# A change to a kernel

A Trainium2 kernel in Tile. Each change is traced through the code before it is run; then its result is given, and at the end why.

## The inputs

From the reference program:

~~~python
D_MODEL = 1024
BATCH = 1
SEQ = 512
DEPTH = 2
DEC_BATCH = 1
DEC_SEQ = 512
PAST_LEN = 128
N_META = 16
N_MIXERS = 2
N_GDN_LAYERS = (DEPTH + 1) // 2
N_MLA_LAYERS = DEPTH // 2
NORM_EPS = 1e-6
GDN_HEADS = 8
GDN_DK = 128
GDN_DV = 256
GDN_CONV = 5
GDN_CHUNK = 64
GDN_QK_WIDTH = GDN_HEADS * GDN_DK
GDN_V_WIDTH = GDN_HEADS * GDN_DV
GDN_CONV_CH = 2 * GDN_QK_WIDTH + GDN_V_WIDTH
GDN_IN = GDN_CONV_CH + GDN_V_WIDTH + 4 * GDN_HEADS
MLA_HEADS = 16
MLA_Q_LORA = 512
MLA_KV_LORA = 256
MLA_NOPE = 128
MLA_ROPE = 64
MLA_DQK = MLA_NOPE + MLA_ROPE
MLA_DV = 128
MLA_V_WIDTH = MLA_HEADS * MLA_DV
MLA_IN = MLA_Q_LORA + MLA_KV_LORA + MLA_ROPE + MLA_V_WIDTH
ROPE_THETA = 10000.0
Q_BLOCK = 128
kernel_name = 'hybrid_gdn_mla_bidir_encoder'
_drawn_inputs = setup_inputs
def setup_inputs(seed: int = 0) -> dict:
    key = jax.random.key(seed)
    ks = jax.random.split(key, 20)
    f32 = jnp.float32
    def nrm(k, shape, scale):
        return jax.random.normal(k, shape, f32) * scale
    def gain(k, shape):
        return 1.0 + 0.02 * jax.random.normal(k, shape, f32)
    dt = jnp.exp(jax.random.uniform(ks[6], (N_GDN_LAYERS, 2, GDN_HEADS), f32,
                                    math.log(0.001), math.log(0.1)))
    dt_bias = dt + jnp.log(-jnp.expm1(-dt))
    a_log = jnp.log(jax.random.uniform(ks[5], (N_GDN_LAYERS, 2, GDN_HEADS), f32, 1.0, 16.0))
    return {
        'x_prompt': nrm(ks[0], (BATCH, SEQ, D_MODEL), 1.0),
        'x_sample': nrm(ks[1], (DEC_BATCH, DEC_SEQ, D_MODEL), 1.0),
        'meta_tokens': nrm(ks[2], (N_META, D_MODEL), 1.0),
        'ln_g': gain(ks[3], (DEPTH, D_MODEL)),
        'gdn_w_in': nrm(ks[4], (N_GDN_LAYERS, D_MODEL, GDN_IN), D_MODEL ** -0.5),
        'gdn_conv_w': nrm(ks[7], (N_GDN_LAYERS, GDN_CONV, GDN_CONV_CH), GDN_CONV ** -0.5),
        'gdn_a_log': a_log,
        'gdn_dt_bias': dt_bias,
        'gdn_o_norm_g': gain(ks[8], (N_GDN_LAYERS, GDN_DV)),
        'gdn_w_out': nrm(ks[9], (N_GDN_LAYERS, GDN_V_WIDTH, D_MODEL), GDN_V_WIDTH ** -0.5),
        'mla_w_in': nrm(ks[10], (N_MLA_LAYERS, D_MODEL, MLA_IN), D_MODEL ** -0.5),
        'mla_q_norm_g': gain(ks[11], (N_MLA_LAYERS, MLA_Q_LORA)),
        'mla_kv_norm_g': gain(ks[12], (N_MLA_LAYERS, MLA_KV_LORA)),
        'mla_w_uq': nrm(ks[13], (N_MLA_LAYERS, MLA_Q_LORA, MLA_HEADS * MLA_DQK), MLA_Q_LORA ** -0.5),
        'mla_w_ukv': nrm(ks[14], (N_MLA_LAYERS, MLA_KV_LORA, MLA_HEADS * (MLA_NOPE + MLA_DV)), MLA_KV_LORA ** -0.5),
        'mla_qk_q_g': gain(ks[15], (N_MLA_LAYERS, MLA_DQK)),
        'mla_qk_k_g': gain(ks[16], (N_MLA_LAYERS, MLA_DQK)),
        'mla_w_out': nrm(ks[17], (N_MLA_LAYERS, MLA_V_WIDTH, D_MODEL), MLA_V_WIDTH ** -0.5),
    }
def setup_inputs(seed=0):
    import zlib
    import numpy as np
    out = dict(_drawn_inputs(seed))
    spreads = {}
    factors = {'ln_g': 3.461,
     'gdn_o_norm_g': 5.683,
     'mla_q_norm_g': 8.0,
     'mla_kv_norm_g': 8.0,
     'mla_qk_q_g': 8.0,
     'mla_qk_k_g': 8.0}
    for name, (base, spread) in spreads.items():
        noise = np.random.default_rng([zlib.crc32(name.encode()), seed]).standard_normal(out[name].shape)
        drawn = base * np.exp(spread * noise) if base else spread * noise
        out[name] = __import__('jax').numpy.asarray(drawn.astype(out[name].dtype))
    for name, factor in factors.items():
        out[name] = (out[name] * factor).astype(out[name].dtype)
    return out
~~~

## The kernel

This version passes the check below. Parts that the changes do not touch are left out, as marked.

~~~python
from contextlib import ExitStack
import concourse.bass as bass
import concourse.tile as tile
from concourse import mybir
from concourse._compat import with_exitstack
F32 = mybir.dt.float32
F32R = mybir.dt.float32r
F16 = mybir.dt.float16
AF = mybir.ActivationFunctionType
ALU = mybir.AluOpType
AX = mybir.AxisListType
PSUM = bass.MemoryType.PSUM
DRAM = bass.MemoryType.DRAM
T = 528
NM = 16
EPS = 1e-6
KC = (0, 264)
class Trunk:
    def __init__(self, ctx, tc, ins, outs):
        self.tc, self.nc, self.ins, self.outs = tc, tc.nc, ins, outs
        self.ctx = ctx
        self.cn = ctx.enter_context(tc.tile_pool(name="cn", bufs=1))
        self.dr = ctx.enter_context(tc.tile_pool(name="dr", space=DRAM, bufs=1))
        self.sa = ctx.enter_context(tc.tile_pool(name="sa", bufs=1, reuse_waits="tile"))
        self.n = 0
        self.inner = None
        self.next_pool(self.BUFS1, self.PBUFS1)
    def next_pool(self, bufs, pbufs):
        if self.inner is not None:
            self.inner.close()
        self.inner = self.ctx.enter_context(ExitStack())
        self.BUFS, self.PBUFS = bufs, pbufs
        self.sb = self.inner.enter_context(self.tc.tile_pool(name="sb", bufs=1, reuse_waits="tile"))
        self.ps = self.inner.enter_context(self.tc.tile_pool(name="ps", space=PSUM, bufs=1, reuse_waits="tile"))
    BUFSA = dict(hnH=1, hnL=1, wraw=3, wh=3, wl=3, acc=4, raw=2)
    BUFS1 = dict(th=2, kq=3, kd0=3, kd1=3, kdm=3, kn=3, qe=4, bp=4, ssq=2, vt=2, zs=2, T1=2, X1=2, Xm=3,
                 D=3, B=2, atm=4, Dm=2, Q=2, oa=2, S0=2, S1=2, r=2, v=2, osq=2, y=2, ss=4, rs=4, sq=2, big=3,
                 beta=2, gg=2, gh=2, gl=2, ex=2, ne=2)
    BUFS2 = dict(sqH=2, sqL=2, kH=3, kL=3, qH=3, qL=3, kst=2, zs=2, qs=4, P=2, SQ0=2, SQ1=2, RL=2, mx=3, sm=3, PM=2)
    PBUFS2 = dict(pj=2, S=2, tr=1, x=1)
    PBUFS1 = dict(pj=2, tr=2, lv=1, ch0=1, ch1=1, po=1)
    def t(self, tag, shape, dt=F32):
        if tag in self.BUFSA:
            b = self.BUFSA[tag]
            return self.sa.tile(shape, dt, tag=tag, name=tag, bufs=b)
        b = self.BUFS.get(tag, 1)
        return self.sb.tile(shape, dt, tag=tag, name=tag, bufs=b)
    def keep(self, tag, shape, dt=F32):
        return self.cn.tile(shape, dt, tag=tag, name=tag, bufs=1)
    def p(self, tag, shape):
        b = self.PBUFS.get(tag, 1)
        return self.ps.tile(shape, F32, tag=tag, name=tag, bufs=b)
    def d(self, tag, shape, dt=F32):
        self.n += 1
        return self.dr.tile(shape, dt, tag=f"{tag}{self.n}", name=f"{tag}{self.n}")
    def mm3(self, out, a, b, first=True, last=True):
        (ah, al), (bh, bl) = a, b
        mm = self.nc.tensor.matmul
        mm(out, ah, bh, start=first, stop=False)
        mm(out, ah, bl, start=False, stop=False)
        mm(out, al, bh, start=False, stop=last)
    def sub(self, eng, out, a, hi):
        if hi.dtype == F32R:
            hi = hi.bitcast(F32)
        eng.tensor_tensor(out, a, hi, op=ALU.subtract)
    def rsqrt(self, out, a):
        n = a.shape[0]
        self.nc.gpsimd.tensor_tensor(out, a, self.mhalf[:n, 0:a.shape[1]], op=ALU.pow)
    def setup(self):
        nc, I = self.nc, self.ins
        G = nc.gpsimd
        ones = self.ones = self.keep("ones", [128, 128])
# ... lines 73 to 76 left out
        G.memset(self.eps, EPS)
        def sel(name, cm, step, base, op, keep=False):
            o = (self.keep if keep else self.t)(name, [128, 128])
            G.affine_select(o, ones, pattern=[[step, 128]], base=base, channel_multiplier=cm, compare_op=op, fill=0.0)
            return o
        self.ident = sel("ident", 1, -1, 0, ALU.is_equal, True)
# ... lines 83 to 99 left out
        G.affine_select(b16, b16, pattern=[[16, 8]], base=15, channel_multiplier=-1,
                        compare_op=ALU.is_ge, fill=0.0)
# ... lines 102 to 107 left out
        G.affine_select(self.i16, self.i16, pattern=[[1, 16], [-1, 16]], base=0, channel_multiplier=0,
                        compare_op=ALU.is_equal, fill=0.0)
# ... lines 110 to 120 left out
        def rows(ap, n):
            nonlocal row
            nc.sync.dma_start(cb[row:row + n], ap)
            row += n
# ... lines 125 to 142 left out
        self.cqg = vec[:, 162:166]
        self.ckvg = vec[:, 166:168]
        self.qkg = self.keep("qkg", [128, 1])
# ... lines 146 to 155 left out
        nc.vector.tensor_scalar(self.nea, self.nea, -1.0, None, op0=ALU.mult)
    def weights(self, parts, kt, width=128, hk=4):
        nc = self.nc
        res = []
        for k0 in range(0, kt, hk):
            raw = self.t("wraw", [128, hk, width])
            for off, ap in parts:
                w = ap.shape[1]
                nc.sync.dma_start(raw[:, :, off:off + w], ap[128 * k0:128 * (k0 + hk)].rearrange("(k p) c -> p k c", p=128))
            wh = self.t("wh", [128, hk, width], F32R)
            wl = self.t("wl", [128, hk, width], F32R)
            nc.scalar.copy(wh, raw)
            self.sub(nc.gpsimd, wl, raw, wh)
            for k in range(hk):
                res.append((wh[:, k], wl[:, k]))
        return res
    def project(self, w, rhs, kt, c0, n, tag="pj", m=128):
        ps = self.p(tag, [m, n])
        for k in range(kt):
            self.mm3(ps, w[k], (rhs[0][:, k, c0:c0 + n], rhs[1][:, k, c0:c0 + n]),
                     first=(k == 0), last=(k == kt - 1))
        return ps
    def tiles(self):
        return [(4, 0, NM)] + [(i, NM + 128 * i, 128) for i in range(4)]
    def load_x(self, s, i, n):
        xt = self.t("big", [128, 1024])
        src = self.ins["meta_tokens"] if i == 4 else self.ins["x_prompt" if s == 0 else "x_sample"][0, 128 * i:128 * i + 128]
        self.nc.sync.dma_start(xt[:n], src)
        return xt
    def l1_norm(self, s):
# ... lines 186 to 190 left out
        for i, c0, n in self.tiles():
# ... lines 192 to 205 left out
        return hh, hl
    def l1_gates(self, s, hn):
        nc = self.nc
        w = self.weights([(0, self.ins["gdn_w_in"][0, :, 6144:6176])], 8, 32)
        baT = self.t("acc", [32, T])
        for c0 in KC:
# ... lines 212 to 215 left out
        ps = self.p("tr", [128, 5, 32])
        for i, c0, n in self.tiles():
# ... lines 218 to 230 left out
        nc.scalar.activation(a, a, AF.Ln, bias=1.0)
# ... lines 232 to 258 left out
        return g
    def conv_silu(self, w, hn, u, acc):
        nc = self.nc
        raw = self.t("raw", [128, T + 4])
        nc.gpsimd.memset(raw[:, 0:2], 0.0)
        nc.gpsimd.memset(raw[:, T + 2:T + 4], 0.0)
        for c0 in KC:
# ... lines 266 to 271 left out
        nc.scalar.activation(th, acc, AF.Tanh, scale=0.5)
        nc.vector.scalar_tensor_tensor(acc, th, 1.0, acc, op0=ALU.add, op1=ALU.mult)
    def split(self, name, src, shape, eng=None):
        h = self.t(name + "H", shape, F32R)
        l = self.t(name + "L", shape, F32R)
        self.nc.scalar.copy(h, src)
        self.sub(eng or self.nc.vector, l, src, h)
        return h, l
    def gdn_front(self, s, h, hn, g):
        nc = self.nc
        V, A, G, PE = nc.vector, nc.scalar, nc.gpsimd, nc.tensor
        W = self.ins["gdn_w_in"][0]
# ... lines 284 to 306 left out
        ps = self.p("tr", [16, 2, 128])
# ... lines 308 to 314 left out
        kn = self.t("kn", [128, 5])
# ... lines 316 to 322 left out
        D = [Df[:, 0:4], Df[:, 4:8]]
# ... lines 324 to 341 left out
        ps = self.p("tr", [16, 2, 16])
# ... lines 343 to 347 left out
        V.tensor_tensor(Dm, Dm, self.mpair, op=ALU.mult)
        B = self.t("B", [128, 8, 128])
# ... lines 350 to 363 left out
        ps = self.p("tr", [16, 2, 16])
# ... lines 365 to 379 left out
        Y = self.t("Y", [66, 16, 16])
# ... lines 381 to 387 left out
        YT = self.t("Bs", [66, 16, 16])
# ... lines 389 to 406 left out
        return dict(s=s, h=h, hn=hn, g=g, kq=kq, kd=kd, kdm=kdm, kn=kn, qe=qe, bp=bp, at=at, atm=atm,
                    B=B, T1=T1, X1=X1, Xm=Xm)
    def gdn_inverse(self, u):
        nc = self.nc
        V, A, PE = nc.vector, nc.scalar, nc.tensor
# ... lines 412 to 424 left out
        Q = self.t("Q", [128, 8, 16])
# ... lines 426 to 442 left out
        Q = self.t("Q", [128, 8, 32])
# ... lines 444 to 459 left out
        Q = self.t("Q", [128, 4, 64])
        sides = ((0, slice(0, 64), slice(64, 128)), (1, slice(64, 128), slice(0, 64)))
# ... lines 462 to 470 left out
    def gdn_values(self, u):
        nc = self.nc
        V, A, PE = nc.vector, nc.scalar, nc.tensor
        W = self.ins["gdn_w_in"][0]
        h, hn, kn = u["h"], u["hn"], u["kn"]
        vt = u["vt"] = self.t("vt", [128, 5, 256])
        zs = u["zs"] = self.t("zs", [128, 2, T])
# ... lines 478 to 496 left out
    def gdn_scan(self, u, yd, pend):
        nc = self.nc
        V, A, PE = nc.vector, nc.scalar, nc.tensor
        h, g, kq, kd, kdm, qe, bp, at, atm, Xm, XF, vt, zs = (
            u[k] for k in ("h", "g", "kq", "kd", "kdm", "qe", "bp", "at", "atm", "Xm", "XF", "vt", "zs"))
# ... lines 502 to 523 left out
        S = [self.t("S%d" % d, [128, 256]) for d in range(2)]
# ... lines 525 to 563 left out
        return [lambda i=i: out(i) for i in (3, 4)]
    def out_transpose_x(self, s, hd):
        nc = self.nc
        for i, c0, n in self.tiles():
            xt = self.load_x(s, i, n)
            for g in range(2):
                ps = self.p("tr", [128, 4, n])
                for k in range(4):
                    nc.tensor.transpose(ps[:, k], xt[:n, (4 * g + k) * 128:(4 * g + k + 1) * 128], self.ident[:n, :n])
                ev = self.t("ev", [128, 4, n])
                nc.scalar.copy(ev, ps)
                nc.sync.dma_start(hd[4 * g:4 * g + 4, :, c0:c0 + n].rearrange("k p c -> p k c"), ev)
    def out_proj(self, yd, W, src, dst, q0, chunk, tags, finish=None):
        nc = self.nc
        ncol = T - q0
        for half in range(2):
            tH, tL = tags[half % len(tags)]
            yh = self.t(tH, [128, 8, T], F32R)
            yl = self.t(tL, [128, 8, T], F32R)
            for k in range(8):
                yt = self.t("acc", [128, T])
                nc.sync.dma_start(yt[:, 0:ncol], yd[8 * half + k])
                nc.scalar.copy(yh[:, k, 0:ncol], yt[:, 0:ncol])
                self.sub(nc.vector, yl[:, k, 0:ncol], yt[:, 0:ncol], yh[:, k, 0:ncol])
            for m in range(8):
                w = self.weights([(0, W[1024 * half:1024 * half + 1024, 128 * m:128 * m + 128])], 8)
                r = self.t("raw", [128, T + 4])
                nc.sync.dma_start(r[:, 0:ncol], src[m, :, q0:T] if half == 0 else dst[m])
                for c0 in range(0, ncol, chunk):
                    ps = self.project(w, (yh, yl), 8, c0, chunk)
                    nc.vector.tensor_tensor(r[:, c0:c0 + chunk], r[:, c0:c0 + chunk], ps, op=ALU.add)
                if half == 1 and finish is not None:
                    finish(m, r)
                else:
                    nc.sync.dma_start(dst[m], r[:, 0:ncol])
    def ln_rsqrt(self, x):
        self.nc.scalar.activation(x, x, AF.Ln)
        self.nc.scalar.activation(x, x, AF.Exp, scale=-0.5)
    def l2_setup(self, rc, rs):
        nc = self.nc
        self.rc = self.t("rc", [128, T])
        self.rs_ = self.t("rsn", [128, T])
        nc.sync.dma_start(self.rc, rc)
        nc.sync.dma_start(self.rs_, rs)
        self.ones_r = self.t("onesr", [128, 128], F32R)
        nc.vector.tensor_copy(self.ones_r, self.ones)
        self.pst = [self.t("pst%d" % i, [80, 512], F32R) for i in range(2)]
        self.vst = [self.t("vst%d" % i, [80, 256], F32R) for i in range(2)]
        for t in self.pst + self.vst:
            nc.gpsimd.memset(t.bitcast(F32), 0.0)
    def swap(self, dst, src, c):
        for a, b in ((0, 32), (32, 0), (64, 96), (96, 64)):
            self.nc.sync.dma_start(dst[a:a + 32, 0:c], src[b:b + 32, 0:c])
    def colsum(self, ps, hl, c0, n, first, last):
        mm = self.nc.tensor.matmul
        mm(ps, self.ones_r, hl[0][:, c0:c0 + n], start=first, stop=False)
        mm(ps, self.ones_r, hl[1][:, c0:c0 + n], start=False, stop=last)
    def l2_prep(self, s, hd):
        nc = self.nc
        V, A, G, PE = nc.vector, nc.scalar, nc.gpsimd, nc.tensor
        W = self.ins["mla_w_in"][0]
        pss = [self.p("pj", [128, 264]) for _ in KC]
# ... lines 626 to 633 left out
        rs = self.t("acc", [128, T])
        for c, c0 in enumerate(KC):
            V.tensor_scalar(rs[:, c0:c0 + 264], pss[c], 1.0 / 1024, EPS, op0=ALU.mult, op1=ALU.add)
        self.ln_rsqrt(rs)
        hh = self.t("h2H", [128, 8, T], F32R)
        hl = self.t("h2L", [128, 8, T], F32R)
        for k in range(8):
# ... lines 641 to 644 left out
            self.sub(V, hl[:, k], h1, hh[:, k])
        hn = (hh, hl)
        def lowrank(col, m, q0, chunk, g, scale, nm):
            ncol = T - q0
            oh = self.t(nm + "H", [128, m, ncol], F32R)
            ol = self.t(nm + "L", [128, m, ncol], F32R)
            chunks = range(0, ncol, chunk)
            pss = [self.p("x", [128, chunk]) for _ in chunks]
            for j in range(m):
                w = self.weights([(0, W[:, col + 128 * j:col + 128 * j + 128])], 8)
                for c, c0 in enumerate(chunks):
                    cs = slice(c0, c0 + chunk)
                    ps = self.project(w, hn, 8, q0 + c0, chunk)
                    A.copy(oh[:, j, cs], ps)
                    self.sub(V, ol[:, j, cs], ps, oh[:, j, cs])
                    sq = self.t("raw", [128, chunk])
                    A.activation(sq, ps, AF.Square)
                    self.colsum(pss[c], self.split("sq", sq, [128, chunk]), 0, chunk, j == 0, j == m - 1)
            rs = self.t("acc", [128, ncol])
            for c, c0 in enumerate(chunks):
                V.tensor_scalar(rs[:, c0:c0 + chunk], pss[c], scale, EPS, op0=ALU.mult, op1=ALU.add)
            self.ln_rsqrt(rs)
            for j in range(m):
                x = self.t("acc", [128, ncol])
                G.tensor_tensor(x, oh[:, j].bitcast(F32), ol[:, j].bitcast(F32), op=ALU.add)
                V.scalar_tensor_tensor(x, x, g[:, j:j + 1], rs, op0=ALU.mult, op1=ALU.mult)
                A.copy(oh[:, j], x)
                self.sub(V, ol[:, j], x, oh[:, j])
            return oh, ol
        ckv = lowrank(512, 2, 0, 264, self.ckvg, 1.0 / 256, "ckv")
        w = self.weights([(0, W[:, 768:832]), (64, W[:, 768:832])], 8)
        kpg = self.t("acc", [128, T])
        sqpe = self.t("sqpe", [64, T])
        for c0 in KC:
# ... lines 679 to 683 left out
        kpr = self.t("kpr", [128, T])
        V.tensor_tensor(kpr, kpg, self.rc, op=ALU.mult)
        V.tensor_tensor(sw, sw, self.rs_, op=ALU.mult)
        V.tensor_tensor(kpr, kpr, sw, op=ALU.add)
        cq = lowrank(0, 4, NM, 512, self.cqg, 1.0 / 512, "cq")
        return dict(hn=hn, ckv=ckv, cq=cq, kpr=kpr, sqpe=sqpe)
    def l2_pair(self, s, hp, c, yd):
        nc = self.nc
        V, A, G, PE = nc.vector, nc.scalar, nc.gpsimd, nc.tensor
        UQ, UKV, W = self.ins["mla_w_uq"][0], self.ins["mla_w_ukv"][0], self.ins["mla_w_in"][0]
        hs = (2 * hp, 2 * hp + 1)
        cq, ckv, hn = c["cq"], c["ckv"], c["hn"]
        rs = self.t("rs2", [128, 2, T])
        sides = [(slice(64 * j, 64 * j + 64), slice(64 - 64 * j, 128 - 64 * j)) for j in range(2)]
        w = self.weights([(64 * j, UQ[:, 192 * h + 128:192 * h + 192]) for j, h in enumerate(hs)], 4)
        ps = self.project(w, cq, 4, 0, 512)
        qg = self.t("qg", [128, 512])
        A.activation(qg, ps, AF.Copy, scale=self.qrg)
        sqr = self.t("sqr", [128, 512])
# ... lines 703 to 707 left out
        V.tensor_tensor(qg, qg, sw, op=ALU.add)
        RL = self.t("RL", [128, 512], F32R)
        SQ = [self.t("SQ%d" % j, [128, 512], F32R) for j in range(2)]
        for j, (o, nn) in enumerate(sides):
            A.copy(SQ[j][o], qg[o])
            nc.sync.dma_start(SQ[j][nn].bitcast(F32), SQ[j][o].bitcast(F32))
            self.sub(V, RL[o], qg[o], SQ[j][o])
        kr = self.t("kr", [128, 2, T])
# ... lines 716 to 722 left out
            G.tensor_tensor(sq[0:64], sq[0:64], c["sqpe"], op=ALU.add)
# ... lines 724 to 729 left out
        qn, qs = [], []
        for j, h in enumerate(hs):
            o = sides[j][0]
            w = self.weights([(0, UQ[:, 192 * h:192 * h + 128])], 4)
            ps = self.project(w, cq, 4, 0, 512)
            qH = self.t("qH", [128, 512], F32R)
            qL = self.t("qL", [128, 512], F32R)
            A.activation(qH, ps, AF.Copy, scale=self.qkg)
            sq = self.t("raw", [128, 512])
            A.activation(sq, ps, AF.Square)
            V.scalar_tensor_tensor(qL, ps, self.qkg, qH.bitcast(F32), op0=ALU.mult, op1=ALU.subtract)
            G.tensor_tensor(sq[o], sq[o], sqr[o], op=ALU.add)
            ps = self.p("x", [128, 4])
            for i in range(4):
                PE.matmul(ps[:, i:i + 1], sq[:, 128 * i:128 * i + 128], self.ones[:, 0:1], start=True, stop=True)
            t = self.t("qs", [128, 4])
            V.tensor_scalar(t, ps, 192 * EPS, None, op0=ALU.add)
            self.rsqrt(t, t)
            qn.append((qH, qL))
            qs.append(t)
        w = self.weights([(128 * j, UKV[:, 256 * h + 128:256 * h + 256]) for j, h in enumerate(hs)], 2, width=256, hk=2)
        VH, VL = self.V2[hp % 2, 0], self.V2[hp % 2, 1]
# ... lines 752 to 759 left out
        ps = self.p("pj", [16, 256])
        for k in range(2):
            self.mm3(ps, (ckv[0][:, k, 0:NM], ckv[1][:, k, 0:NM]), w[k], first=(k == 0), last=(k == 1))
        vst = self.vst[hp % 2]
# ... lines 764 to 766 left out
        kn, kpe = [], []
        for j in range(2):
            o, nn = sides[j]
            V.tensor_tensor(kr[:, j], kr[:, j], rs[:, j], op=ALU.mult)
            kn.append(self.split("k", kr[:, j], [128, T]))
            kp = self.t("acc", [128, T])
            G.tensor_tensor(kp, c["kpr"], rs[:, j], op=ALU.mult)
            kst = self.t("kst", [128, T], F32R)
            A.copy(kst, kp)
            self.sub(V, kst[nn], kp[nn], kst[nn])
            kpe.append(kst)
        for j, h in enumerate(hs):
            o = sides[j][0]
            (qH, qL), (kH, kL), kst = qn[j], kn[j], kpe[j]
            w = self.weights([(0, W[:, 832 + 128 * h:960 + 128 * h])], 8)
            ps = self.project(w, hn, 8, NM, 512)
            zs = self.t("zs", [128, 512])
            A.activation(zs, ps, AF.Tanh, scale=0.5)
            V.scalar_tensor_tensor(zs, zs, 1.0, ps, op0=ALU.add, op1=ALU.mult)
            PT = self.t("hnH", [128, 8, T], F32R)
            PTH, PTL = PT[:, 0:4, 0:512], PT[:, 4:8, 0:512]
            PM = self.t("PM", [128, 4, NM])
            for qt in range(4):
                cs = slice(128 * qt, 128 * qt + 128)
                S = self.p("S", [128, 2, 512])
                for ci, c0 in enumerate(KC):
                    kc = slice(c0, c0 + 264)
                    so = S[:, ci, 0:264]
                    self.mm3(so, (qH[:, cs], qL[:, cs]), (kH[:, kc], kL[:, kc]), last=False)
                    PE.matmul(so, SQ[j][:, cs], kst[:, kc], start=False, stop=False)
                    PE.matmul(so, RL[o, cs], kst[o, kc], start=False, stop=True)
                Sv = S[:, :, 0:264]
                mx = self.t("mx", [128, 1])
                V.tensor_reduce(mx, Sv, axis=AX.XY, op=ALU.max, negate=True)
                V.tensor_scalar(mx, mx, qs[j][:, qt:qt + 1], None, op0=ALU.mult)
                P = self.t("P", [128, 2, 264])
                sm = self.t("sm", [128, 1])
                A.activation(P, Sv, AF.Exp, bias=mx, scale=qs[j][:, qt:qt + 1], accum_out=sm)
                V.reciprocal(sm, sm)
                P = P.rearrange("p a b -> p (a b)")
                V.tensor_scalar(PM[:, qt], P[:, 0:NM], sm, None, op0=ALU.mult)
                V.tensor_scalar(P[:, NM:], P[:, NM:], sm, None, op0=ALU.mult)
                pt = self.p("tr", [128, 4, 128])
                for kt_ in range(4):
                    PE.transpose(pt[:, kt_], P[:, NM + 128 * kt_:NM + 128 * kt_ + 128], self.ident)
                A.copy(PTH[:, :, cs], pt)
                self.sub(V, PTL[:, :, cs], pt, PTH[:, :, cs])
            pst = self.pst[j]
            pm = self.p("tr", [16, 512])
            for qt in range(4):
                PE.transpose(pm[:, 128 * qt:128 * qt + 128], PM[:, qt], self.ident)
            A.copy(pst[0:16], pm)
            A.copy(pst[32:48], pm)
            self.sub(V, pst[64:80], pm, pst[0:16])
            po = self.p("tr", [128, 512])
            vc = slice(128 * j, 128 * j + 128)
            for kt_ in range(4):
                self.mm3(po, (VH[:, kt_, vc], VL[:, kt_, vc]), (PTH[:, kt_], PTL[:, kt_]), first=(kt_ == 0), last=False)
            PE.matmul(po, vst[:, vc], pst, start=False, stop=True)
            V.scalar_tensor_tensor(zs, po, 0.5, zs, op0=ALU.mult, op1=ALU.mult)
            nc.sync.dma_start(yd[h], zs)
    def run(self, rc, rs):
        nc, I = self.nc, self.ins
        self.setup()
        y1 = [self.d("y1", [16, 128, T]) for _ in range(2)]
        hp = [self.d("hp", [8, 128, T]) for _ in range(2)]
        h1 = [self.d("h1", [8, 128, T]) for _ in range(2)]
        units = [(s, h) for s in range(2) for h in range(8)]
        pend, front, cur = [], {}, {}
        def start(i):
            if i >= 16:
                return
            s, h = units[i]
            if h == 0:
                cur["hn"] = self.l1_norm(s)
                cur["g"] = self.l1_gates(s, cur["hn"])
            front[i] = self.gdn_front(s, h, cur["hn"], cur["g"])
        start(0)
        start(1)
        self.gdn_inverse(front[0])
        for i, (s, h) in enumerate(units):
            u = front.pop(i)
            if h != 7:
                self.gdn_values(u)
            pend = self.gdn_scan(u, y1[s], pend)
            if i + 1 < 16:
                self.gdn_inverse(front[i + 1])
            if h == 6:
                self.gdn_values(front[i + 1])
            start(i + 2)
        for f in pend:
            f()
        for s in range(2):
            self.out_transpose_x(s, hp[s])
        tA, tC = ("hnH", "hnL"), ("h2H", "h2L")
        self.out_proj(y1[0], I["gdn_w_out"][0], hp[0], h1[0], 0, 264, [tA])
        self.next_pool(self.BUFS2, self.PBUFS2)
        self.l2_setup(rc, rs)
        y2 = [self.d("y2", [16, 128, 512]) for _ in range(2)]
        hq = [self.d("hq", [8, 128, 512]) for _ in range(2)]
        for s in range(2):
            c = self.l2_prep(s, h1[s])
            if s == 0:
                self.out_proj(y1[1], I["gdn_w_out"][0], hp[1], h1[1], 0, 264, [tA])
                v2 = self.t("hnL", [128, 8, T], F32R).rearrange("p a b -> p (a b)")
                self.V2 = v2[:, 0:4096].rearrange("p (b l k c) -> p b l k c", b=2, l=2, k=4)
                self.V2 = {(b, l): self.V2[:, b, l] for b in range(2) for l in range(2)}
            for p in range(8):
                self.l2_pair(s, p, c, y2[s])
        for s in range(2):
            ov = self.outs[s][0].rearrange("(t p) c -> p t c", p=128)
            def finish(m, r):
                ps = self.p("tr", [128, 4, 128])
                for i in range(4):
                    nc.tensor.transpose(ps[:, i], r[:, 128 * i:128 * i + 128], self.ident)
                o = self.t("P", [128, 4, 128])
                nc.scalar.copy(o, ps)
                nc.sync.dma_start(ov[:, :, 128 * m:128 * m + 128], o)
            self.out_proj(y2[s], I["mla_w_out"][0], h1[s], hq[s], NM, 512, [tC, tA], finish)
@with_exitstack
def hybrid_trunk_kernel(ctx: ExitStack, tc: tile.TileContext, ins, rope_cos, rope_sin, outs):
    Trunk(ctx, tc, ins, outs).run(rope_cos, rope_sin)
_INS = ["x_prompt", "x_sample", "meta_tokens", "ln_g", "gdn_w_in", "gdn_conv_w", "gdn_a_log", "gdn_dt_bias",
        "gdn_o_norm_g", "gdn_w_out", "mla_w_in", "mla_q_norm_g", "mla_kv_norm_g", "mla_w_uq", "mla_w_ukv",
        "mla_qk_q_g", "mla_qk_k_g", "mla_w_out"]
_OUTS = [((1, 512, 1024), "float32"), ((1, 512, 1024), "float32")]
def _rope_tables():
    import numpy as np
    inv = np.power(10000.0, -np.arange(0, 64, 2, dtype=np.float64) / 64).astype(np.float32)
    ang = (np.arange(T, dtype=np.float32)[:, None] * inv[None]).astype(np.float32).astype(np.float64)
    c, s = np.cos(ang).T, np.sin(ang).T
    cos = np.concatenate([c, c, c, c], 0).astype(np.float32)
    sin = np.concatenate([-s, s, -s, s], 0).astype(np.float32)
    return np.ascontiguousarray(cos), np.ascontiguousarray(sin)
def kernel(**inputs):
# ... lines 902 to 909 left out
    for name, a in [(n, inputs[n]) for n in _INS] + [("rope_cos", cos), ("rope_sin", sin)]:
        a = _np.ascontiguousarray(a)
        arrays[f"in_{name}_dram"] = a
        args[name] = nc.dram_tensor(f"in_{name}_dram", a.shape, _mybir.dt.from_np(a.dtype), kind="ExternalInput").ap()
    outs = []
    for i, (shape, dtype) in enumerate(_OUTS):
        dt = _mybir.dt.from_np(_np.dtype(dtype))
        outs.append(nc.dram_tensor(f"out_{i}_dram", shape, dt, kind="ExternalOutput").ap())
    with _tile.TileContext(nc, schedule_with_timeline_sim=True) as tc:
# ... lines 919 to 922 left out
~~~

## The check

Each version is built for the chip and then run in the instruction-level simulator with its race detector on. The run must end, and the outputs must be finite and agree with the reference within bounds. A version can fail by a data race, a semaphore race, a deadlock, NaN or inf, wrong values, a read of memory that it has not written, or a refusal by the build. The simulator fills memory that was never written with NaN and refuses most reads of bytes that still belong to an earlier tile. Tile gives a tile its slot at its first write; tiles of one tag take their slots in the order in which the code first writes them, while other ready work may be reordered; a deadlock over slots is found when the kernel is built.

## Change 1, to the kernel above

~~~diff
--- before.py
+++ after.py
@@ -16,8 +16,8 @@
 EPS = 1e-6
 KC = (0, 264)
 class Trunk:
-    def __init__(self, ctx, tc, ins, outs):
-        self.tc, self.nc, self.ins, self.outs = tc, tc.nc, ins, outs
+    def __init__(self, ctx, tc, ins, outs, dbg=None):
+        self.tc, self.nc, self.ins, self.outs, self.dbg = tc, tc.nc, ins, outs, dbg or {}
         self.ctx = ctx
         self.cn = ctx.enter_context(tc.tile_pool(name="cn", bufs=1))
         self.dr = ctx.enter_context(tc.tile_pool(name="dr", space=DRAM, bufs=1))
@@ -30,22 +30,33 @@
             self.inner.close()
         self.inner = self.ctx.enter_context(ExitStack())
         self.BUFS, self.PBUFS = bufs, pbufs
+        self.sz = {k: v for k, v in self.sz.items() if v[2]}
         self.sb = self.inner.enter_context(self.tc.tile_pool(name="sb", bufs=1, reuse_waits="tile"))
         self.ps = self.inner.enter_context(self.tc.tile_pool(name="ps", space=PSUM, bufs=1, reuse_waits="tile"))
     BUFSA = dict(hnH=1, hnL=1, wraw=3, wh=3, wl=3, acc=4, raw=2)
     BUFS1 = dict(th=2, kq=3, kd0=3, kd1=3, kdm=3, kn=3, qe=4, bp=4, ssq=2, vt=2, zs=2, T1=2, X1=2, Xm=3,
                  D=3, B=2, atm=4, Dm=2, Q=2, oa=2, S0=2, S1=2, r=2, v=2, osq=2, y=2, ss=4, rs=4, sq=2, big=3,
                  beta=2, gg=2, gh=2, gl=2, ex=2, ne=2)
-    BUFS2 = dict(sqH=2, sqL=2, kH=3, kL=3, qH=3, qL=3, kst=2, zs=2, qs=4, P=2, SQ0=2, SQ1=2, RL=2, mx=3, sm=3, PM=2)
+    BUFS2 = dict(sqH=2, sqL=2, kH=3, kL=3, qH=3, qL=3, kst=2, zs=2, qs=4, P=2, SQ0=2, SQ1=2, RL=2, mx=3, sm=3)
     PBUFS2 = dict(pj=2, S=2, tr=1, x=1)
     PBUFS1 = dict(pj=2, tr=2, lv=1, ch0=1, ch1=1, po=1)
+    sz = {}
+    def note(self, tag, shape, dt, b, k):
+        n = 2 if dt == F16 else 4
+        for x in shape[1:]:
+            n *= x
+        n = -(-n // 32) * 32
+        self.sz[tag] = (max(n, self.sz.get(tag, (0,))[0]), b, k)
     def t(self, tag, shape, dt=F32):
         if tag in self.BUFSA:
             b = self.BUFSA[tag]
+            self.note(tag, shape, dt, b, True)
             return self.sa.tile(shape, dt, tag=tag, name=tag, bufs=b)
         b = self.BUFS.get(tag, 1)
+        self.note(tag, shape, dt, b, False)
         return self.sb.tile(shape, dt, tag=tag, name=tag, bufs=b)
     def keep(self, tag, shape, dt=F32):
+        self.note(tag, shape, dt, 1, True)
         return self.cn.tile(shape, dt, tag=tag, name=tag, bufs=1)
     def p(self, tag, shape):
         b = self.PBUFS.get(tag, 1)
@@ -596,6 +607,7 @@
                     finish(m, r)
                 else:
                     nc.sync.dma_start(dst[m], r[:, 0:ncol])
+                yield
     def ln_rsqrt(self, x):
         self.nc.scalar.activation(x, x, AF.Ln)
         self.nc.scalar.activation(x, x, AF.Exp, scale=-0.5)
@@ -618,11 +630,11 @@
         mm = self.nc.tensor.matmul
         mm(ps, self.ones_r, hl[0][:, c0:c0 + n], start=first, stop=False)
         mm(ps, self.ones_r, hl[1][:, c0:c0 + n], start=False, stop=last)
-    def l2_prep(self, s, hd):
+    def l2_prep(self, s, hd, out):
         nc = self.nc
         V, A, G, PE = nc.vector, nc.scalar, nc.gpsimd, nc.tensor
         W = self.ins["mla_w_in"][0]
-        pss = [self.p("pj", [128, 264]) for _ in KC]
+        pss = [self.p(t, [128, 264]) for t in ("x", "tr")]
         for k in range(8):
             h1 = self.t("acc", [128, T])
             nc.sync.dma_start(h1, hd[k])
@@ -635,6 +647,7 @@
         for c, c0 in enumerate(KC):
             V.tensor_scalar(rs[:, c0:c0 + 264], pss[c], 1.0 / 1024, EPS, op0=ALU.mult, op1=ALU.add)
         self.ln_rsqrt(rs)
+        yield
         hh = self.t("h2H", [128, 8, T], F32R)
         hl = self.t("h2L", [128, 8, T], F32R)
         for k in range(8):
@@ -644,12 +657,13 @@
             A.copy(hh[:, k], h1)
             self.sub(V, hl[:, k], h1, hh[:, k])
         hn = (hh, hl)
+        yield
         def lowrank(col, m, q0, chunk, g, scale, nm):
             ncol = T - q0
             oh = self.t(nm + "H", [128, m, ncol], F32R)
             ol = self.t(nm + "L", [128, m, ncol], F32R)
             chunks = range(0, ncol, chunk)
-            pss = [self.p("x", [128, chunk]) for _ in chunks]
+            pss = [self.p(t, [128, chunk]) for t, _ in zip(("x", "tr"), chunks)]
             for j in range(m):
                 w = self.weights([(0, W[:, col + 128 * j:col + 128 * j + 128])], 8)
                 for c, c0 in enumerate(chunks):
@@ -660,6 +674,8 @@
                     sq = self.t("raw", [128, chunk])
                     A.activation(sq, ps, AF.Square)
                     self.colsum(pss[c], self.split("sq", sq, [128, chunk]), 0, chunk, j == 0, j == m - 1)
+                if len(chunks) == 1 and j + 1 < m:
+                    yield
             rs = self.t("acc", [128, ncol])
             for c, c0 in enumerate(chunks):
                 V.tensor_scalar(rs[:, c0:c0 + chunk], pss[c], scale, EPS, op0=ALU.mult, op1=ALU.add)
@@ -671,7 +687,8 @@
                 A.copy(oh[:, j], x)
                 self.sub(V, ol[:, j], x, oh[:, j])
             return oh, ol
-        ckv = lowrank(512, 2, 0, 264, self.ckvg, 1.0 / 256, "ckv")
+        ckv = yield from lowrank(512, 2, 0, 264, self.ckvg, 1.0 / 256, "ckv")
+        yield
         w = self.weights([(0, W[:, 768:832]), (64, W[:, 768:832])], 8)
         kpg = self.t("acc", [128, T])
         sqpe = self.t("sqpe", [64, T])
@@ -685,16 +702,17 @@
         V.tensor_tensor(kpr, kpg, self.rc, op=ALU.mult)
         V.tensor_tensor(sw, sw, self.rs_, op=ALU.mult)
         V.tensor_tensor(kpr, kpr, sw, op=ALU.add)
-        cq = lowrank(0, 4, NM, 512, self.cqg, 1.0 / 512, "cq")
-        return dict(hn=hn, ckv=ckv, cq=cq, kpr=kpr, sqpe=sqpe)
-    def l2_pair(self, s, hp, c, yd):
+        yield
+        cq = yield from lowrank(0, 4, NM, 512, self.cqg, 1.0 / 512, "cq")
+        out.update(hn=hn, ckv=ckv, cq=cq, kpr=kpr, sqpe=sqpe)
+        yield
+    def pair(self, s, hp, c, yd):
+        return dict(s=s, hp=hp, c=c, yd=yd, hs=(2 * hp, 2 * hp + 1), q={}, qs={}, k={}, kst={}, zs={})
+    SIDES = [(slice(64 * j, 64 * j + 64), slice(64 - 64 * j, 128 - 64 * j)) for j in range(2)]
+    def pair_qrope(self, u):
         nc = self.nc
         V, A, G, PE = nc.vector, nc.scalar, nc.gpsimd, nc.tensor
-        UQ, UKV, W = self.ins["mla_w_uq"][0], self.ins["mla_w_ukv"][0], self.ins["mla_w_in"][0]
-        hs = (2 * hp, 2 * hp + 1)
-        cq, ckv, hn = c["cq"], c["ckv"], c["hn"]
-        rs = self.t("rs2", [128, 2, T])
-        sides = [(slice(64 * j, 64 * j + 64), slice(64 - 64 * j, 128 - 64 * j)) for j in range(2)]
+        UQ, cq, hs = self.ins["mla_w_uq"][0], u["c"]["cq"], u["hs"]
         w = self.weights([(64 * j, UQ[:, 192 * h + 128:192 * h + 192]) for j, h in enumerate(hs)], 4)
         ps = self.project(w, cq, 4, 0, 512)
         qg = self.t("qg", [128, 512])
@@ -708,11 +726,18 @@
         V.tensor_tensor(qg, qg, sw, op=ALU.add)
         RL = self.t("RL", [128, 512], F32R)
         SQ = [self.t("SQ%d" % j, [128, 512], F32R) for j in range(2)]
-        for j, (o, nn) in enumerate(sides):
+        for j, (o, nn) in enumerate(self.SIDES):
             A.copy(SQ[j][o], qg[o])
             nc.sync.dma_start(SQ[j][nn].bitcast(F32), SQ[j][o].bitcast(F32))
             self.sub(V, RL[o], qg[o], SQ[j][o])
-        kr = self.t("kr", [128, 2, T])
+        u.update(sqr=sqr, RL=RL, SQ=SQ)
+    def pair_k(self, u):
+        nc = self.nc
+        V, A, G, PE = nc.vector, nc.scalar, nc.gpsimd, nc.tensor
+        UKV, c, hs = self.ins["mla_w_ukv"][0], u["c"], u["hs"]
+        ckv = c["ckv"]
+        rs = u["rs"] = self.t("rs2", [128, 2, T])
+        kr = u["kr"] = self.t("kr", [128, 2, T])
         for j, h in enumerate(hs):
             w = self.weights([(0, UKV[:, 256 * h:256 * h + 128])], 2, hk=2)
             sq = self.t("raw", [128, T])
@@ -727,26 +752,32 @@
                 self.colsum(ps, hl, c0, 264, True, True)
                 V.tensor_scalar(rs[:, j, c0:c0 + 264], ps, 1.0 / 192, EPS, op0=ALU.mult, op1=ALU.add)
         self.ln_rsqrt(rs)
-        qn, qs = [], []
-        for j, h in enumerate(hs):
-            o = sides[j][0]
-            w = self.weights([(0, UQ[:, 192 * h:192 * h + 128])], 4)
-            ps = self.project(w, cq, 4, 0, 512)
-            qH = self.t("qH", [128, 512], F32R)
-            qL = self.t("qL", [128, 512], F32R)
-            A.activation(qH, ps, AF.Copy, scale=self.qkg)
-            sq = self.t("raw", [128, 512])
-            A.activation(sq, ps, AF.Square)
-            V.scalar_tensor_tensor(qL, ps, self.qkg, qH.bitcast(F32), op0=ALU.mult, op1=ALU.subtract)
-            G.tensor_tensor(sq[o], sq[o], sqr[o], op=ALU.add)
-            ps = self.p("x", [128, 4])
-            for i in range(4):
-                PE.matmul(ps[:, i:i + 1], sq[:, 128 * i:128 * i + 128], self.ones[:, 0:1], start=True, stop=True)
-            t = self.t("qs", [128, 4])
-            V.tensor_scalar(t, ps, 192 * EPS, None, op0=ALU.add)
-            self.rsqrt(t, t)
-            qn.append((qH, qL))
-            qs.append(t)
+    def pair_q(self, u, j):
+        nc = self.nc
+        V, A, G, PE = nc.vector, nc.scalar, nc.gpsimd, nc.tensor
+        UQ, cq, sqr, h = self.ins["mla_w_uq"][0], u["c"]["cq"], u["sqr"], u["hs"][j]
+        o = self.SIDES[j][0]
+        w = self.weights([(0, UQ[:, 192 * h:192 * h + 128])], 4)
+        ps = self.project(w, cq, 4, 0, 512)
+        qH = self.t("qH", [128, 512], F32R)
+        qL = self.t("qL", [128, 512], F32R)
+        A.activation(qH, ps, AF.Copy, scale=self.qkg)
+        sq = self.t("raw", [128, 512])
+        A.activation(sq, ps, AF.Square)
+        V.scalar_tensor_tensor(qL, ps, self.qkg, qH.bitcast(F32), op0=ALU.mult, op1=ALU.subtract)
+        G.tensor_tensor(sq[o], sq[o], sqr[o], op=ALU.add)
+        ps = self.p("x", [128, 4])
+        for i in range(4):
+            PE.matmul(ps[:, i:i + 1], sq[:, 128 * i:128 * i + 128], self.ones[:, 0:1], start=True, stop=True)
+        t = self.t("qs", [128, 4])
+        V.tensor_scalar(t, ps, 192 * EPS, None, op0=ALU.add)
+        self.rsqrt(t, t)
+        u["q"][j] = qH, qL
+        u["qs"][j] = t
+    def pair_v(self, u):
+        nc = self.nc
+        V, A, G, PE = nc.vector, nc.scalar, nc.gpsimd, nc.tensor
+        UKV, ckv, hs, hp = self.ins["mla_w_ukv"][0], u["c"]["ckv"], u["hs"], u["hp"]
         w = self.weights([(128 * j, UKV[:, 256 * h + 128:256 * h + 256]) for j, h in enumerate(hs)], 2, width=256, hk=2)
         VH, VL = self.V2[hp % 2, 0], self.V2[hp % 2, 1]
         for tp in range(2):
@@ -764,67 +795,82 @@
         A.copy(vst[0:16], ps)
         A.copy(vst[64:80], ps)
         self.sub(V, vst[32:48], ps, vst[0:16])
-        kn, kpe = [], []
-        for j in range(2):
-            o, nn = sides[j]
-            V.tensor_tensor(kr[:, j], kr[:, j], rs[:, j], op=ALU.mult)
-            kn.append(self.split("k", kr[:, j], [128, T]))
-            kp = self.t("acc", [128, T])
-            G.tensor_tensor(kp, c["kpr"], rs[:, j], op=ALU.mult)
-            kst = self.t("kst", [128, T], F32R)
-            A.copy(kst, kp)
-            self.sub(V, kst[nn], kp[nn], kst[nn])
-            kpe.append(kst)
-        for j, h in enumerate(hs):
-            o = sides[j][0]
-            (qH, qL), (kH, kL), kst = qn[j], kn[j], kpe[j]
-            w = self.weights([(0, W[:, 832 + 128 * h:960 + 128 * h])], 8)
-            ps = self.project(w, hn, 8, NM, 512)
-            zs = self.t("zs", [128, 512])
-            A.activation(zs, ps, AF.Tanh, scale=0.5)
-            V.scalar_tensor_tensor(zs, zs, 1.0, ps, op0=ALU.add, op1=ALU.mult)
-            PT = self.t("hnH", [128, 8, T], F32R)
-            PTH, PTL = PT[:, 0:4, 0:512], PT[:, 4:8, 0:512]
-            PM = self.t("PM", [128, 4, NM])
-            for qt in range(4):
-                cs = slice(128 * qt, 128 * qt + 128)
-                S = self.p("S", [128, 2, 512])
-                for ci, c0 in enumerate(KC):
-                    kc = slice(c0, c0 + 264)
-                    so = S[:, ci, 0:264]
-                    self.mm3(so, (qH[:, cs], qL[:, cs]), (kH[:, kc], kL[:, kc]), last=False)
-                    PE.matmul(so, SQ[j][:, cs], kst[:, kc], start=False, stop=False)
-                    PE.matmul(so, RL[o, cs], kst[o, kc], start=False, stop=True)
-                Sv = S[:, :, 0:264]
-                mx = self.t("mx", [128, 1])
-                V.tensor_reduce(mx, Sv, axis=AX.XY, op=ALU.max, negate=True)
-                V.tensor_scalar(mx, mx, qs[j][:, qt:qt + 1], None, op0=ALU.mult)
-                P = self.t("P", [128, 2, 264])
-                sm = self.t("sm", [128, 1])
-                A.activation(P, Sv, AF.Exp, bias=mx, scale=qs[j][:, qt:qt + 1], accum_out=sm)
-                V.reciprocal(sm, sm)
-                P = P.rearrange("p a b -> p (a b)")
-                V.tensor_scalar(PM[:, qt], P[:, 0:NM], sm, None, op0=ALU.mult)
-                V.tensor_scalar(P[:, NM:], P[:, NM:], sm, None, op0=ALU.mult)
-                pt = self.p("tr", [128, 4, 128])
-                for kt_ in range(4):
-                    PE.transpose(pt[:, kt_], P[:, NM + 128 * kt_:NM + 128 * kt_ + 128], self.ident)
-                A.copy(PTH[:, :, cs], pt)
-                self.sub(V, PTL[:, :, cs], pt, PTH[:, :, cs])
-            pst = self.pst[j]
-            pm = self.p("tr", [16, 512])
-            for qt in range(4):
-                PE.transpose(pm[:, 128 * qt:128 * qt + 128], PM[:, qt], self.ident)
-            A.copy(pst[0:16], pm)
-            A.copy(pst[32:48], pm)
-            self.sub(V, pst[64:80], pm, pst[0:16])
-            po = self.p("tr", [128, 512])
-            vc = slice(128 * j, 128 * j + 128)
-            for kt_ in range(4):
-                self.mm3(po, (VH[:, kt_, vc], VL[:, kt_, vc]), (PTH[:, kt_], PTL[:, kt_]), first=(kt_ == 0), last=False)
-            PE.matmul(po, vst[:, vc], pst, start=False, stop=True)
-            V.scalar_tensor_tensor(zs, po, 0.5, zs, op0=ALU.mult, op1=ALU.mult)
-            nc.sync.dma_start(yd[h], zs)
+        u.update(VH=VH, VL=VL, vst=vst)
+    def pair_knorm(self, u, j):
+        nc = self.nc
+        V, A, G, PE = nc.vector, nc.scalar, nc.gpsimd, nc.tensor
+        c, kr, rs = u["c"], u["kr"], u["rs"]
+        o, nn = self.SIDES[j]
+        V.tensor_tensor(kr[:, j], kr[:, j], rs[:, j], op=ALU.mult)
+        u["k"][j] = self.split("k", kr[:, j], [128, T])
+        kp = self.t("acc", [128, T])
+        G.tensor_tensor(kp, c["kpr"], rs[:, j], op=ALU.mult)
+        kst = self.t("kst", [128, T], F32R)
+        A.copy(kst, kp)
+        self.sub(V, kst[nn], kp[nn], kst[nn])
+        u["kst"][j] = kst
+    def pair_z(self, u, j):
+        nc = self.nc
+        V, A, G, PE = nc.vector, nc.scalar, nc.gpsimd, nc.tensor
+        W, hn, h = self.ins["mla_w_in"][0], u["c"]["hn"], u["hs"][j]
+        w = self.weights([(0, W[:, 832 + 128 * h:960 + 128 * h])], 8)
+        ps = self.project(w, hn, 8, NM, 512)
+        zs = u["zs"][j] = self.t("zs", [128, 512])
+        A.activation(zs, ps, AF.Tanh, scale=0.5)
+        V.scalar_tensor_tensor(zs, zs, 1.0, ps, op0=ALU.add, op1=ALU.mult)
+    def pair_scores(self, u, j, qt):
+        nc = self.nc
+        V, A, G, PE = nc.vector, nc.scalar, nc.gpsimd, nc.tensor
+        o, (qH, qL), (kH, kL) = self.SIDES[j][0], u["q"][j], u["k"][j]
+        SQ, RL, kst, qs = u["SQ"], u["RL"], u["kst"][j], u["qs"]
+        cs = slice(128 * qt, 128 * qt + 128)
+        S = self.p("S", [128, 2, 512])
+        for ci, c0 in enumerate(KC):
+            kc = slice(c0, c0 + 264)
+            so = S[:, ci, 0:264]
+            self.mm3(so, (qH[:, cs], qL[:, cs]), (kH[:, kc], kL[:, kc]), last=False)
+            PE.matmul(so, SQ[j][:, cs], kst[:, kc], start=False, stop=False)
+            PE.matmul(so, RL[o, cs], kst[o, kc], start=False, stop=True)
+        Sv = S[:, :, 0:264]
+        mx = self.t("mx", [128, 1])
+        V.tensor_reduce(mx, Sv, axis=AX.XY, op=ALU.max, negate=True)
+        V.tensor_scalar(mx, mx, qs[j][:, qt:qt + 1], None, op0=ALU.mult)
+        P = self.t("P", [128, 2, 264])
+        sm = self.t("sm", [128, 1])
+        A.activation(P, Sv, AF.Exp, bias=mx, scale=qs[j][:, qt:qt + 1], accum_out=sm)
+        V.reciprocal(sm, sm)
+        P = P.rearrange("p a b -> p (a b)")
+        V.tensor_scalar(P, P, sm, None, op0=ALU.mult)
+        u["SP"] = S, P
+    def pair_out(self, u, j, qt, S, P):
+        nc = self.nc
+        V, A, G, PE = nc.vector, nc.scalar, nc.gpsimd, nc.tensor
+        VH, VL, vst, zs = u["VH"], u["VL"], u["vst"], u["zs"][j]
+        pst = self.pst[j]
+        vc = slice(128 * j, 128 * j + 128)
+        cs = slice(128 * qt, 128 * qt + 128)
+        pt = S[:, 0].rearrange("p (a b) -> p a b", a=4)
+        pm = S[0:16, 1, 0:128]
+        for kt_ in range(4):
+            PE.transpose(pt[:, kt_], P[:, NM + 128 * kt_:NM + 128 * kt_ + 128], self.ident)
+        PE.transpose(pm, P[:, 0:NM], self.ident)
+        PTH, PTL = self.PT[qt // 2]
+        hc = slice(128 * (qt % 2), 128 * (qt % 2) + 128)
+        A.copy(PTH[:, :, hc], pt)
+        self.sub(V, PTL[:, :, hc], pt, PTH[:, :, hc])
+        A.copy(pst[0:16, cs], pm)
+        A.copy(pst[32:48, cs], pm)
+        self.sub(V, pst[64:80, cs], pm, pst[0:16, cs])
+        if qt % 2 == 0:
+            return
+        po = self.p("tr", [128, 256])
+        h2 = slice(128 * qt - 128, 128 * qt + 128)
+        for kt_ in range(4):
+            self.mm3(po, (VH[:, kt_, vc], VL[:, kt_, vc]), (PTH[:, kt_], PTL[:, kt_]), first=(kt_ == 0), last=False)
+        PE.matmul(po, vst[:, vc], pst[:, h2], start=False, stop=True)
+        V.scalar_tensor_tensor(zs[:, h2], po, 0.5, zs[:, h2], op0=ALU.mult, op1=ALU.mult)
+        if qt == 3:
+            nc.sync.dma_start(u["yd"][u["hs"][j]], zs)
     def run(self, rc, rs):
         nc, I = self.nc, self.ins
         self.setup()
@@ -859,30 +905,76 @@
         for s in range(2):
             self.out_transpose_x(s, hp[s])
         tA, tC = ("hnH", "hnL"), ("h2H", "h2L")
-        self.out_proj(y1[0], I["gdn_w_out"][0], hp[0], h1[0], 0, 264, [tA])
+        def drain(g):
+            for _ in g:
+                pass
+        drain(self.out_proj(y1[0], I["gdn_w_out"][0], hp[0], h1[0], 0, 264, [tA]))
         self.next_pool(self.BUFS2, self.PBUFS2)
         self.l2_setup(rc, rs)
         y2 = [self.d("y2", [16, 128, 512]) for _ in range(2)]
         hq = [self.d("hq", [8, 128, 512]) for _ in range(2)]
-        for s in range(2):
-            c = self.l2_prep(s, h1[s])
-            if s == 0:
-                self.out_proj(y1[1], I["gdn_w_out"][0], hp[1], h1[1], 0, 264, [tA])
-                v2 = self.t("hnL", [128, 8, T], F32R).rearrange("p a b -> p (a b)")
-                self.V2 = v2[:, 0:4096].rearrange("p (b l k c) -> p b l k c", b=2, l=2, k=4)
-                self.V2 = {(b, l): self.V2[:, b, l] for b in range(2) for l in range(2)}
-            for p in range(8):
-                self.l2_pair(s, p, c, y2[s])
-        for s in range(2):
+        drain(self.out_proj(y1[1], I["gdn_w_out"][0], hp[1], h1[1], 0, 264, [tC, tA]))
+        v2 = self.t("hnL", [128, 8, T], F32R).rearrange("p a b -> p (a b)")
+        self.V2 = v2[:, 0:4096].rearrange("p (b l k c) -> p b l k c", b=2, l=2, k=4)
+        pt = self.t("hnH", [128, 8, T], F32R).rearrange("p a b -> p (a b)")
+        pt = pt[:, 0:4096].rearrange("p (b l k c) -> p b l k c", b=2, l=2, k=4)
+        self.PT = [(pt[:, b, 0], pt[:, b, 1]) for b in range(2)]
+        ctx = [{}, {}]
+        units = [self.pair(s, p, ctx[s], y2[s]) for s in range(2) for p in range(8)]
+        def head(u):
+            self.pair_qrope(u)
+            yield
+            yield
+            self.pair_k(u)
+            yield
+            self.pair_q(u, 0)
+            yield
+            self.pair_v(u)
+            yield
+            self.pair_q(u, 1)
+            self.pair_knorm(u, 0)
+            self.pair_knorm(u, 1)
+            yield
+            self.pair_z(u, 0)
+            yield
+        def finish(s):
             ov = self.outs[s][0].rearrange("(t p) c -> p t c", p=128)
-            def finish(m, r):
+            def f(m, r):
                 ps = self.p("tr", [128, 4, 128])
                 for i in range(4):
                     nc.tensor.transpose(ps[:, i], r[:, 128 * i:128 * i + 128], self.ident)
                 o = self.t("P", [128, 4, 128])
                 nc.scalar.copy(o, ps)
                 nc.sync.dma_start(ov[:, :, 128 * m:128 * m + 128], o)
-            self.out_proj(y2[s], I["mla_w_out"][0], h1[s], hq[s], NM, 512, [tC, tA], finish)
+            return f
+        ends = [self.out_proj(y2[s], I["mla_w_out"][0], h1[s], hq[s], NM, 512, [tC, tA], finish(s)) for s in range(2)]
+        drain(self.l2_prep(0, h1[0], ctx[0]))
+        drain(head(units[0]))
+        self.pair_scores(units[0], 0, 0)
+        for i, u in enumerate(units):
+            edge = i % 8 == 7
+            if not edge:
+                fill = head(units[i + 1])
+            else:
+                fill = self.l2_prep(1, h1[1], ctx[1]) if i == 7 else ends[0]
+            zat = 0 if edge else 1
+            for n in range(8):
+                if n == zat:
+                    self.pair_z(u, 1)
+                if n != zat or not edge:
+                    next(fill, None)
+                S, P = u["SP"]
+                if n < 7:
+                    self.pair_scores(u, (n + 1) // 4, (n + 1) % 4)
+                elif i == 7:
+                    drain(fill)
+                    drain(head(units[8]))
+                    self.pair_scores(units[8], 0, 0)
+                elif i < 15:
+                    self.pair_scores(units[i + 1], 0, 0)
+                self.pair_out(u, n // 4, n % 4, S, P)
+        for g in ends:
+            drain(g)
 @with_exitstack
 def hybrid_trunk_kernel(ctx: ExitStack, tc: tile.TileContext, ins, rope_cos, rope_sin, outs):
     Trunk(ctx, tc, ins, outs).run(rope_cos, rope_sin)
@@ -915,7 +1007,7 @@
     for i, (shape, dtype) in enumerate(_OUTS):
         dt = _mybir.dt.from_np(_np.dtype(dtype))
         outs.append(nc.dram_tensor(f"out_{i}_dram", shape, dt, kind="ExternalOutput").ap())
-    with _tile.TileContext(nc, schedule_with_timeline_sim=True) as tc:
+    with _tile.TileContext(nc, schedule_with_timeline_sim=False) as tc:
         hybrid_trunk_kernel(tc, args, args["rope_cos"], args["rope_sin"], outs)
     r = _run(nc, [arrays], core_ids=[0])
     return tuple(r.results[0][f"out_{i}_dram"] for i in range(len(_OUTS)))
~~~

### Trace

1. Hunks in order.
- `__init__` gains `dbg`. `next_pool`, `note` and `sz` add size bookkeeping. `PM` leaves `BUFS2`.
- `out_proj` gains `yield` after each `m`.
- `l2_prep` becomes a generator. Its `pss` moves from tag `pj` to `x`, `tr`, and `lowrank`'s `pss` from `x`, `x` to `x`, `tr`. Results go to `out.update`.
- `l2_pair` splits into `pair_qrope`, `pair_k`, `pair_q`, `pair_v`, `pair_knorm`, `pair_z`, `pair_scores`, `pair_out`.
- `pair_out` transposes into the `S` tile itself. `PT` is one long-lived `hnH` tile, and `po` is `[128, 256]` on `tr`.
- `run` interleaves the generators. The line `self.V2 = {(b, l): ...}` is removed.
- `schedule_with_timeline_sim` becomes False.

2. Bookkeeping. `self.sz` resolves to the class attribute `sz = {}` at the first `next_pool` call, and an instance dict replaces it. `note` emits no instruction. No effect on the device.

3. `self.V2`. It is now the view from `rearrange("p (b l k c) -> p b l k c", b=2, l=2, k=4)`, of shape `[128, 2, 2, 4, 256]`. `pair_v` keeps `VH, VL = self.V2[hp % 2, 0], self.V2[hp % 2, 1]`. Before, these were dict keys yielding `V2[:, b, l]`, shape `[128, 4, 256]`. Does the same text still select that view? No. Slicing is NumPy-like (`tile[0, :]` is the first row), so the first index now picks partition `hp % 2` and the second picks `b`. The partition axis is dropped, leaving `[l=2, k=4, c=256]`.
- For hp=0, `VH` is partition 0, element 0 onward, and `VL` is partition 0, element 2048 onward.
- The leading dim has count 2 and step 1024 elements, while a tile row is 8·528 = 4224 elements.
- `self.PT` beside it is indexed `pt[:, b, 0]`, the intended form.

4. First use of that view. `drain(head(units[0]))` runs `pair_v` right after `l2_prep(0)`, `pair_qrope`, `pair_k` and `pair_q(u, 0)`. The body of `for tp in range(2)` that writes `VH`, `VL` is left out. The printed reader is `self.mm3(po, (VH[:, kt_, vc], VL[:, kt_, vc]), (PTH[:, kt_], PTL[:, kt_]), ...)`.
- `VH[:, kt_, vc]` is `[2, 128]` as the stationary operand, and `PTH[:, kt_]` is `[128, 256]`.
- The contraction lengths are 2 and 128, so `lhsT.T @ rhs` is not defined.
- The Trainium skill, "SBUF — State Buffer", states that dim 0 of an engine operand must step exactly one row of the tensor, and that the compiler back end refuses any other step. A step of 1024 against 4224 breaks that rule.

This operand cannot be built, whichever instruction touches it first.

5. `l2_prep` PSUM. `PBUFS2` is pj=2, S=2 (two banks each), tr=1, x=1, which is 2+4+1+1 = 8 banks, unchanged. `pss` on `x` and `tr` are each 1056 bytes per partition, within one bank. For ckv there are two chunks, and `len(chunks) == 1` is false, so no yield falls while `tr` is held. For cq only `x` is held across yields. Between those yields only `pair_scores` and `pair_out` run, on `S` and `tr`, so `x` is not requested by anyone else.

6. `pair_out` on `S`. `pt = S[:, 0]` fills bank 0 with 512 columns, and `pm = S[0:16, 1, 0:128]` sits in bank 1. Both overwrite scores after the `Exp` activation and the `tensor_reduce` have read `Sv`; these are accesses to one tile, which Tile tracks. ScalarE and VectorE both read `pm`, and Tile serializes same-bank pairs of two engines within a tensor. Slots: at trip n, scores n+1 are written before `pair_out` n. Scores n+1 need the slot of n−1, whose readers were issued one trip earlier, so two slots suffice. `P` with two slots follows the same count in the ordinary trips.

7. `PT` indexing. `PTH` is `[128, 4, 256]`.
- qt=0 writes b=0, columns 0:128.
- qt=1 writes columns 128:256, then `po` is formed with `h2` = 0:256.
- qt=3 uses b=1 and `h2` = 256:512, then the DMA of `zs` follows.

`pst[:, h2]` has both 128-column halves written by then, and its other rows were zeroed in `l2_setup`. The scaling `P, P, sm` now covers the meta columns too, matching the old `PM`. The indices are consistent.

8. Ordinary trip, slots. `head` has seven yields, the second an empty step. With `zat` = 1, n=0 runs qrope, n=2 k, n=3 q0, n=4 v, n=5 q1 and both knorm, n=6 z0.
- `kst` has 2 slots. At n=5 the next `kst[0]` takes the slot of the current `kst[0]`, whose scores ended at n=2.
- The next `kst[1]` is also written at n=5 and needs the current `kst[1]`'s slot. That slot is read by `pair_scores(u, 1, 2)` later in n=5 and by `(u, 1, 3)` at n=6. The write is issued ahead of readers it must wait for.
- Those readers do not depend on the new `kst`, and other ready work may be reordered, so a cycle is possible but not shown.
- `kH` has 3 slots and meets the same pattern: cur0, cur1 and next0 fill them, and next1 takes the slot of cur0, which is free.
- `zs` has 2 slots. Next z0 at n=6 takes the slot of current z0, stored at n=3.

9. Edge i=7. `zat` = 0, so `pair_z(u, 1)` reads `hn` before `l2_prep(1)` rewrites `h2H`, which has one slot. At n=7, `pair_scores(units[8], 0, 0)` needs the `S` slot of trip 6, already released in program order. `h1[1]` is written by the earlier drained `out_proj`.

10. Edge i=15. `ends[0]` advances 7 steps, all in half 0 on `tC`; `pair_z(u, 1)` has already read `hn`. Half 1 asks for `hnH` and `hnL` only in the final drain, after the last `pair_out` reads `PT` and `V2`. `y2[0]` is complete by i=7, so this order holds.

11. Space. `PM` goes away and no new SBUF tag appears in the printed lines, so no sum is needed.

12. Weighing. The fault of steps 3 and 4 arises on every schedule, while instructions are traced or compiled. It is met at unit 0's `pair_v` or at the latest the first `mm3` on `po`. The possible `kst` slot cycle of step 8 is not shown and ranks below it. The forecast is that the build refuses the `VH`/`VL` operand for its shape and partition step.

Verdict before the run: the build refuses it (chance of passing: 4 in 100).

### Result

The version was refused by the build.

~~~text
AssertionError: tensor_copy partition size mismatch: AP[0] has 2 partitions, AP[1] has 128 partitions
  line 952, in run: drain(head(units[0]))
  line 909, in drain: for _ in g:
  line 932, in head: self.pair_v(u)
  line 789, in pair_v: A.copy(VH[:, 2 * tp:2 * tp + 2], ps)
~~~

## Trying a fix

Step 3 found this fault. In `A.copy(VH[:, 2 * tp:2 * tp + 2], ps)`, AP[0], with 2 partitions, is the `VH` slice cut by `self.V2[hp % 2, 0]`; AP[1], with 128, is `ps`. The repair restores the dict line that the change removed.

~~~diff
--- before.py
+++ after.py
@@ -917,4 +917,5 @@
         v2 = self.t("hnL", [128, 8, T], F32R).rearrange("p a b -> p (a b)")
         self.V2 = v2[:, 0:4096].rearrange("p (b l k c) -> p b l k c", b=2, l=2, k=4)
+        self.V2 = {(b, l): self.V2[:, b, l] for b in range(2) for l in range(2)}
         pt = self.t("hnH", [128, 8, T], F32R).rearrange("p a b -> p (a b)")
         pt = pt[:, 0:4096].rearrange("p (b l k c) -> p b l k c", b=2, l=2, k=4)
~~~

Each key again yields a `[128, 4, 256]` view, so the copy and the matmuls on `po` see 128 partitions. The patch adds no tile and no bytes. The remaining risk is a fault hidden until now, above all `kst` with 2 slots: the next `kst[1]` waits for scores traced after it. Those scores need nothing from the new tile and can be scheduled first, so a pass is likelier than a deadlock. Chance of passing: 82 in 100.

The patched version passed the check.

The run confirms the restored dict as the cure; the patched version was not run on a chip. It gives up nothing of the change: the interleaving and the transposes into `S` stay. It also shows that 2 slots of `kst` build without a slot deadlock in the printed order. The same fault could instead be mended in `pair_v`, with `self.V2[:, hp % 2, 0]` and `self.V2[:, hp % 2, 1]`; no run tested that.

## Why change 1 failed

The deciding rule comes from the message: destination and source of a copy must have the same number of partitions. Before the change, the pair in `self.V2[hp % 2, 0]` was a dict key, and its value already kept the partition axis. On the raw view the same text indexes partitions first, so `l` ends up as the leading axis.

On a chip. The build refuses this version, so no program exists and nothing reaches a chip.

The trace in hindsight. Step 3 decided it, and it holds.

Step 4 lacked the left-out writer of `VH` and argued from the later `mm3` and the row-step rule (1024 against 4224). The build stopped earlier, at the copy in `pair_v`, the first site that step 12 named, on partition count alone; the other two grounds were not reached.

The `kst` doubt of step 8 is settled by the patched version. It keeps 2 slots and the printed order of the `pair_knorm` calls, and it builds and passes. The scores that the second `kst` write waits for do not depend on the new tile, so the wait closes no cycle.

To carry over. When a refactor removes or rewrites the line that builds a dict of views, find every `name[a, b]` that reads it and work out the shape again: on a raw view the first index applies to the partition axis, and an integer there drops that axis. Compare the resulting partition count with the other operand of the first instruction that uses it.
